# A change to a kernel

A Trainium2 kernel in Tile. Each change is traced through the code before it is run; then its result is given, and at the end why.

## The inputs

From the reference program:

~~~python
D_MODEL = 1024
BATCH = 1
SEQ = 256
DEPTH = 2
N_MEM = 256
EPS = 1e-6
MOBA_HEADS = 8
MOBA_HEAD_DIM = 64
MOBA_BLOCK = 256
MOBA_TOPK = 3
MOBA_Q_CHUNK = 64
A_WIDTH = MOBA_HEADS * MOBA_HEAD_DIM
POOL_WINDOWS = (2, 4, 8, 16)
POOL_GROUP = 128
POOL_WIDTH = POOL_GROUP * len(POOL_WINDOWS)
EV_IN = 3 * A_WIDTH + POOL_WIDTH
EV_MIX = A_WIDTH + POOL_WIDTH
SGU_GROUPS = 4
SGU_GROUP = 128
SGU_CHUNK = 128
SGU_WIDTH = SGU_GROUPS * SGU_GROUP
DN_HEADS = 4
DN_HEAD_DIM = 128
DN_WIDTH = DN_HEADS * DN_HEAD_DIM
DN_CONV = 4
DN_CHUNK = 64
OD_SPLITS = [2 * SGU_WIDTH, 2 * SGU_WIDTH + 3 * DN_WIDTH,
             2 * SGU_WIDTH + 4 * DN_WIDTH, 2 * SGU_WIDTH + 4 * DN_WIDTH + DN_HEADS]
OD_IN = 2 * SGU_WIDTH + 4 * DN_WIDTH + 2 * DN_HEADS
OD_MIX = SGU_WIDTH + DN_WIDTH
XATTN_HEADS = 4
XATTN_HEAD_DIM = D_MODEL // XATTN_HEADS
D_FF = 256 * ((8 * D_MODEL // 3 + 255) // 256)
FFN_CONV = 3
N_EVEN = (DEPTH + 1) // 2
N_ODD = DEPTH // 2
CHUNK = 64
Q_BLOCK = 128
N_GROUPS = 4
def setup_inputs(seed=0):
    out = dict(first_inputs(seed))
    for name, value in second_inputs(seed + 1).items():
        if name != "x":
            out[name + "_2"] = value
    return out
def setup_inputs(seed=0):
    import zlib
    import numpy as np
    out = dict(_drawn_inputs(seed))
    spreads = {}
    factors = {'mem_norm': 5.471,
     'norm_xattn': 6.283,
     'sgu_ln_g': 5.263,
     'sgu_ln_b': 5.908,
     'sgu_b': 4.267,
     'dn_norm_g': 4.935,
     'diff_lambda_2': 2.939,
     'diff_norm_g_2': 3.324,
     'mla_q_norm_g_2': 8.0,
     'mla_kv_norm_g_2': 5.213,
     'band_rel_bias_2': 4.903}
    for name, (base, spread) in spreads.items():
        noise = np.random.default_rng([zlib.crc32(name.encode()), seed]).standard_normal(out[name].shape)
        drawn = base * np.exp(spread * noise) if base else spread * noise
        out[name] = __import__('jax').numpy.asarray(drawn.astype(out[name].dtype))
    for name, factor in factors.items():
        out[name] = (out[name] * factor).astype(out[name].dtype)
    return out
~~~

## The kernel

This version passes the check below. Parts that the changes do not touch are left out, as marked.

~~~python
import math
from contextlib import ExitStack
import numpy as np
import concourse.bass as bass
import concourse.tile as tile
from concourse import mybir
F32 = mybir.dt.float32
F32R = mybir.dt.float32r
U32 = mybir.dt.uint32
AF = mybir.ActivationFunctionType
ALU = mybir.AluOpType
AX = mybir.AxisListType
PSUM = bass.MemoryType.PSUM
DRAM = bass.MemoryType.DRAM
P = 128
T = 256
D = 1024
KD = 8
EPS = 1e-6
# ... lines 20 to 23 left out
PIN = False
MOE_R = 4
MLP = 4
PINS = 3
# ... lines 28 to 33 stand in the diff
C0 = 1.5
FPOOL = True
PACE = ((18, 56), (6.1, 44), (2.1, 24), (12.1, 40), (2, 23), (10.1, 40), (0, 1))
DEBUG = False
def fm_units(w, tiles=2, cw=P):
# ... lines 39 to 56 left out
class Pack:
    def __init__(self):
        self.parts, self.at, self.n = [], {}, 0
    def add(self, name, a):
        a = np.asarray(a, np.float32).reshape(P, -1)
        self.at[name] = (self.n, a.shape[1])
        self.n += a.shape[1]
        self.parts.append(a)
# ... lines 65 to 160 left out
        aq, ak, av, qd, kvd, kr, cq, ck, cv, cqi, cki, cwi, dq, dk, dv = (w[:, p:q] for p, q in zip(cuts[:-1], cuts[1:]))
# ... lines 162 to 186 left out
def raw_in(pool, tag="raw"):
    return lambda: pool.tile([P, U], F32, tag=tag, name="raw")
class K:
    def __init__(self, tc, a, at, out, taps, plan, general):
        self.tc, self.nc, self.a, self.at, self.out, self.taps = tc, tc.nc, a, at, out, taps
# ... lines 192 to 196 left out
        self.held = [0, 0]
        self.room2 = self.seg = self.gated = 0
        self.on_pool = 0
        self.homes, self.raw_home = [], {}
# ... lines 201 to 207 left out
        self.bg = []
# ... lines 209 to 212 left out
    def dv(self, name, *args, n=256, rate=1.05, **kw):
        self.t_dve += 65 + rate * n
        self.last_dve = getattr(self.nc.vector, name)(*args, **kw)
        return self.last_dve
    def copy(self, out, in_, n, fast=False):
        ca, cd = 200 + 0.85 * n, 65 + (0.53 if fast else 1.05) * n
        if self.t_act + ca < self.t_dve + cd:
            self.last_copy = self.act(out, in_, AF.Copy, n=n)
        else:
            self.last_copy = self.dv("tensor_copy", out, in_, n=n, rate=0.53 if fast else 1.05)
# ... lines 223 to 228 left out
    def split(self, hi, lo, src, n, fast=False):
        self.copy(hi, src, n, fast)
        self.dv("tensor_tensor", lo, src, hi.bitcast(F32), op=ALU.subtract, n=n)
    def c(self, name, j=0, w=None):
        i = [name in at for at in self.at].index(True)
        o, n = self.at[i][name]
        return self.packs[i][:, o + j:o + (n if w is None else j + w)]
    def bank(self, *shape, name="ps"):
        return self.ps.tile([P, *shape], F32, tag="B", name=name)
    def load(self, key):
# ... lines 239 to 242 left out
        home = next(h for h in self.homes if (h[2] if self.dry else h[1]))
        raw = home[0]()
# ... lines 245 to 248 left out
    def spread(self, i):
        key, off, w = self.plan[i]
        raw = self.raws[key]
# ... lines 252 to 254 left out
        home = int(self.held[0] >= self.H and not self.dry)
        pool = self.whl2 if home else self.whl
        hi = pool.tile([P, 1024], F32R, tag="hi", name="hi")[:, :w]
# ... lines 258 to 286 left out
    def ahead(self, n):
        if not self.dry:
            self.loads()
            while self.sp < len(self.plan) and self.sp < self.ptr + n:
                key, off, _ = self.plan[self.sp]
                if key not in self.raws or off is not None and self.full():
# ... lines 293 to 300 left out
        self.gate = (self.last_act, self.last_dve)
# ... lines 302 to 305 left out
            self.raw_home[key][1] += self.raw_home[key][2]
    def loads(self, n=None):
        while self.ln < len(self.order) and self.order[self.ln][0] == self.seg and (
# ... lines 309 to 316 stand in the diff
        i = self.ptr
        self.ptr += 1
        key = (self.seg, *key)
        if self.dry:
            self.plan.append((key, off, w))
# ... lines 322 to 329 left out
        return i, self.pieces.pop(i)
    def done(self, i):
        key, off, w = self.plan[i]
        if off is None:
# ... lines 334 to 336 left out
    def run(self, items):
        for f in items:
            f()
    def fill(self, n=1):
        for _ in range(n):
            if self.bg:
                self.bg.pop(0)()
    def fm_items(self, key, x, evac, tiles=2, kt=KD):
        st = {}
# ... lines 346 to 361 left out
    def tm_mm(self, acc, w, x, blk, first, last):
        hi, lo = w
        xh, xl = (v[:, blk * P:(blk + 1) * P] for v in x)
        mm = self.nc.tensor.matmul
        mm(acc, xh, hi, start=first, stop=False)
        mm(acc, xl, hi, start=False, stop=False)
        self.last_mm = mm(acc, xh, lo, start=False, stop=last)
    def tm_items(self, name, x, cw, evac, kt=4):
        st = {}
        n = KD // 2
        def item(p):
            def f():
                if p == 0:
                    st["acc"] = [self.bank(cw, name="pstm") for _ in range(2)]
                i, ws = self.take((name, p // 2), (p % 2) * 2 * cw, 2 * cw)
                for b in range(2):
                    for k in range(2):
                        w = tuple(v[:, k * cw:(k + 1) * cw] for v in ws)
                        self.tm_mm(st["acc"][b], w, x(2 * p + k), b, p == 0 and k == 0, p == n - 1 and k == 1)
                    if p == n - 1:
                        if b == 1:
                            self.done(i)
                        evac(b, st["acc"][b])
                if p < n - 1:
                    self.done(i)
                self.tick()
            return f
        return [item(p) for p in range(n)]
    def full_items(self, name, x, ks, tail=4, mid=None):
        st = {}
# ... lines 392 to 427 left out
        ps = self.bank(T, name="psnr")[0:8]
# ... lines 429 to 438 left out
        st = {}
# ... lines 440 to 452 left out
    def lead_fm(self, name, x, evacs):
        st = {}
        def copy(b, acc):
            st[b] = self.jk.tile([P, 512], F32, tag="gy", name="ls")
            self.copy(st[b], acc, 512)
        def turn(b):
# ... lines 459 to 469 left out
    def gain(self, ap):
        g = self.gp.tile([P, D], F32, tag="gain", name="gain")
        self.nc.sync.dma_start(g, ap.partition_broadcast(P))
        return g
    def power(self, m, n=1):
        r = self.st.tile([P, 8], F32, tag="rs", name="rs")[:, :n]
        self.nc.gpsimd.tensor_tensor(r, m, self.mhalf[:, :n], op=ALU.pow)
        return r
    def rstd(self, ss, mul, n=1):
        m = self.st.tile([P, 8], F32, tag="ms", name="ms")[:, :n]
        self.nc.vector.tensor_scalar(m, ss, mul, EPS, op0=ALU.mult, op1=ALU.add)
        return self.power(m, n)
    def square(self, h, j, ss, junk=None):
# ... lines 483 to 485 left out
    def row_rstd(self, ss):
        m = self.st.tile([P, 1], F32, tag="m1", name="m1")
        self.nc.vector.tensor_scalar(m, ss[:, 0:1], ss[:, 1:2], EPS, op0=ALU.add, op1=ALU.add)
        return self.power(m)
    def norm_apply(self, h, b, r, g, shift, tm):
        out = []
        for j in range(2):
            s = slice(j * 512, (j + 1) * 512)
            xn = self.jk.tile([P, 512], F32, tag="xn", name="xn", bufs=2)
            self.dv("scalar_tensor_tensor", xn, h[:, s], r, g[:, s], op0=ALU.mult, op1=ALU.mult, n=512)
            if shift is not None:
                self.dv("tensor_tensor", xn, xn, shift[:, s], op=ALU.add, n=512)
            if tm is not None:
                self.split(tm[0][:, b, s], tm[1][:, b, s], xn, 512, fast=True)
            out.append(xn)
        return out
    def norm_turn(self, xns, b, dst):
        for j, xn in enumerate(xns):
            ps = self.bank(4, P, name="pst")
            for k in range(4):
                self.nc.tensor.transpose(ps[:, k, :], xn[:, k * P:(k + 1) * P], self.ident)
            hi, lo = (v[:, 4 * j:4 * j + 4, b * P:(b + 1) * P] for v in dst)
            self.split(hi, lo, ps, 512)
    def new_x(self, pool, tag):
        hi = pool.tile([P, KD, T], F32R, tag=tag + "h", name=tag + "h")
        lo = pool.tile([P, KD, T], F32R, tag=tag + "l", name=tag + "l")
        return hi, lo
    @staticmethod
    def get(x):
        hi, lo = x
        return lambda k: (hi[:, k, :], lo[:, k, :])
    def add_h(self, b, h, ps, gate=None):
        s = slice(h * 512, (h + 1) * 512)
        if gate is not None:
            t = self.jk.tile([P, 512], F32, tag=("gy", "junk")[h], name="gy")
# ... lines 521 to 523 left out
    def resid(self, end, g, gate=None, shift=None, tm=None, fill=1, pre=None, lead=None, room=True):
        if lead is not None and room:
            self.extra(3)
        self.lead = 0 if lead is None else 4
        xn = self.new_x(self.xp, "x")
        if lead is not None:
# ... lines 530 to 546 stand in the diff
                return self.norm_apply(self.h[b], b, r, g, shift, tm)
            out = self.norm_apply(hg[b], b, r, g, shift, tm)
            self.dv("tensor_scalar", self.h[b], hg[b], r1, None, op0=ALU.mult, n=D, rate=0.53)
            return out
        for b, h, ps in end:
# ... lines 552 to 554 left out
            self.square(self.h[b], h, ss[b], ps)
            if pre is not None:
                if (b, h) == (0, 0):
                    hg = self.yp.tile([P, 2, D], F32, tag="yh", name="hg")
                    hg = [hg[:, 0], hg[:, 1]]
                s = slice(h * 512, (h + 1) * 512)
                self.dv("tensor_tensor", hg[b][:, s], self.h[b][:, s], pre[:, s], op=ALU.mult, n=512)
                self.square(hg[b], h, ss2[b], ps)
        self.norm_turn(xns[0], 0, xn)
        xns[1] = apply(1)
        if lead is not None:
            lead[0]()
        else:
            self.fill(fill)
        self.norm_turn(xns[1], 1, xn)
        self.set_gate()
        if lead is not None:
# ... lines 572 to 575 left out
        return xn
    def resid_moe(self, end, gate):
        x = self.new_x(self.xp, "x")
        r = []
        def turn(b):
            self.norm_turn([self.h[b][:, j * 512:(j + 1) * 512] for j in range(2)], b, x)
        self.lead = 0
        for b in range(2):
            ss = self.st.tile([P, 2], F32, tag="ss", name="ss")
            for h in range(2):
                _, _, ps = next(end)
# ... lines 587 to 591 left out
        for _ in end:
# ... lines 593 to 595 left out
    def skew(self, heads, fill):
        n = len(heads)
        for s in range(n + 2):
            if 0 <= s - 1 < n:
                heads[s - 1][1]()
            if 0 <= s - 2 < n:
                heads[s - 2][3]()
            if s < n:
                heads[s][0]()
            if 0 <= s - 1 < n:
                heads[s - 1][2]()
            fill(s)
# ... lines 608 to 614 left out
        st = {}
# ... lines 616 to 645 left out
    def transposed(self, e, n):
        pt = self.bank(n * P, name="pspt")
# ... lines 648 to 652 left out
    def tri_heads(self, n, q, k, v, bias, y, y0, extra=None):
        yh, yl = y
        st = {}
# ... lines 656 to 675 left out
        pw = self.at1.tile([P, 4, P], F32, tag="pw", name="pw")
# ... lines 677 to 685 left out
        yh, yl = y = self.new_x(self.yp, "y")
# ... lines 687 to 714 left out
        self.bg = (self.fm_items(("ev_qk", 1), x, qe(1)) + self.fm_items(("ev_qk", 3), x, ke(1)) +
                   self.fm_items(("ev_p", 0), x, pool(0)) + self.fm_items(("ev_p", 1), x, pool(1)) + self.bg)
# ... lines 717 to 727 left out
    def cross(self, l, x, y, kv):
        nc = self.nc
        k, v = kv
        yh, yl = y
        q = self.at_.tile([P, KD, T], F32, tag="xq", name="xq", bufs=1)
# ... lines 733 to 760 left out
        items, end = self.full_items(f"xo{l}", self.get(y), list(range(KD)))
# ... lines 762 to 766 left out
        def fill(s):
            if s < 3:
                if s or l == 0:
                    self.run(qi[s + 1])
            elif s == 4:
                self.run(items[0:2])
            elif s == 5:
                self.run(items[2:4])
        self.skew([head(h) for h in range(4)], fill)
# ... lines 776 to 786 left out
    def ffn(self, up, down, x, conv=None, lead=False):
        acts = {}
        def pair(j):
            def evac(ps):
                if conv is not None:
# ... lines 792 to 798 left out
                hi = self.ff.tile([P, T], F32R, tag="fh", name="fh", bufs=8)
                lo = self.ff.tile([P, T], F32R, tag="fl", name="fl", bufs=8)
                if conv is not None and FPOOL:
                    self.nc.gpsimd.tensor_tensor(s, s, u, op=ALU.mult)
                    self.copy(hi, s, T, True)
                    self.nc.gpsimd.tensor_tensor(lo, s, hi.bitcast(F32), op=ALU.subtract)
                else:
                    self.dv("tensor_tensor", s, s, u, op=ALU.mult, n=T)
                    self.split(hi, lo, s, T, fast=True)
                acts[j] = (hi, lo)
            return evac if lead and j < 2 else self.fm_items((up, j), x, evac)
        items, end = self.full_items(down, lambda k: acts[k], list(range(22)), tail=3)
        n = 0
        if lead:
            self.lead_q = lambda ps, j: pair(j)(ps)
# ... lines 814 to 820 stand in the diff
        return end
    def odd_mix(self, x, y):
        nc, a = self.nc, self.a
        V = nc.vector
        yh, yl = y
        dn = self.dn
        z = lambda n: dn.tile([P, 2, 4], F32, tag=n, name=n)
        dt4 = lambda n, b, bufs=2: dn.tile([P, 4, P], F32, tag=n, name=f"{n}{b}", bufs=bufs)
# ... lines 829 to 832 left out
        sw = self.jk.tile([P, 4, P], F32, tag="gy", name="sgw")
        sb = self.jk.tile([P, 4, P], F32, tag="xn", name="sgb", bufs=2)
        nc.sync.dma_start(sw, a["sgu_w"].rearrange("p (g t) -> p g t", g=4))
        sr = self.gp.tile([P, 2, 512], F32, tag="gain", name="sgr")
        nc.sync.dma_start(sr, a["sgu_rows"][1:3].partition_broadcast(P))
        nc.sync.dma_start(sb.rearrange("p g t -> p (g t)"), a["sgu_rows"][0].partition_broadcast(P))
        gate, vn = {}, {}
        def gate_out(b, ps):
            gate[b] = dn.tile([P, 4, P], F32, tag="gate", name="gate", bufs=2)
            self.act(gate[b], ps.rearrange("p (h d) -> p h d", h=4), AF.Silu, n=512)
        self.lead_q = gate_out
        self.run(self.rest)
# ... lines 845 to 852 left out
        V.tensor_scalar(u1, e1, 1.0, None, op0=ALU.add)
        self.act(lg, u1, AF.Ln, n=8)
        V.tensor_scalar(beta, beta, 1.0, None, op0=ALU.add)
# ... lines 856 to 858 left out
        V.tensor_tensor(u1, u1, e1, op=ALU.mult)
        V.tensor_tensor(lg, lg, u1, op=ALU.mult)
        V.scalar_tensor_tensor(lg, xa, 0.0, lg, op0=ALU.max, op1=ALU.add)
# ... lines 862 to 882 left out
        gc, gr, qkm, XT, X, AT, dec, gt, A = ({} for _ in range(9))
# ... lines 884 to 912 left out
        items = [i for u in (2, 3, 0, 1, 4, 5) for i in self.fm_items(("od_qkv", u), x, conv(u))]
# ... lines 914 to 930 left out
        V.tensor_tensor(bk, beta, rk, op=ALU.mult)
# ... lines 932 to 1000 left out
        self.bg = (self.bg + self.tm_items("od_v", x, 512, sgu_v) + self.fm_items(("od_u", 0), x, sgu_u(0)) +
                   self.fm_items(("od_u", 1), x, sgu_u(1)) + [spatial] + out)
# ... lines 1003 to 1010 left out
        ps = self.bank(4, P, name="pst")
# ... lines 1012 to 1037 left out
        on = {}
# ... lines 1039 to 1096 left out
    def mix2(self, l, x, y):
        nc, a = self.nc, self.a
        V = nc.vector
        w = self.m2
        yh, yl = y
        at = self.at_
# ... lines 1103 to 1114 left out
        V.tensor_reduce(nlam, pr, axis=AX.X, op=ALU.add)
# ... lines 1116 to 1121 left out
        dv = w.tile([P, 2, 256], F32, tag="dv", name="dv")
# ... lines 1123 to 1130 left out
        qk = {n: tile2(n) for n in ("aq", "ak", "dq", "dk")}
        cqk = w.tile([P, 4, T], F32, tag="cqk", name="cqk")
        qk["cq"], qk["ck"] = cqk[:, 0:2], cqk[:, 2:4]
        qdT = w.tile([P, 3, T], F32, tag="qdT", name="qdT")
        def proj(i, n, scale=None):
            if scale is None:
                return self.fm_items((f"fm{l}", i), x, lambda ps: self.copy(qk[n], ps, 512))
            return self.fm_items((f"fm{l}", i), x, lambda ps: self.scaled(qk[n], ps, scale, 512))
# ... lines 1139 to 1141 left out
        ps = self.bank(2, T, name="pskr")
# ... lines 1143 to 1150 left out
        self.run(self.tm_items(f"dvwi{l}", x, 264, dvwi))
        def index(b, h0):
            def f():
# ... lines 1154 to 1158 left out
                rl = at.tile([P, 2, nk], F32, tag="ex", name="rl")
                self.act(rl, ps, AF.Relu, n=2 * nk)
                for j in range(2):
                    h = h0 + 4 * j
                    if h == 0:
                        self.dv("tensor_scalar", s, rl[:, j], wi[:, b, 0:1], None, op0=ALU.mult, n=nk, rate=0.53)
# ... lines 1165 to 1169 left out
        def top(b, r):
            def f():
# ... lines 1172 to 1175 left out
                if r == 7:
                    s = sc[0][:, cols[b]]
                    self.dv("tensor_scalar", s, s, -3e38, BIG, op0=ALU.not_equal, op1=ALU.mult, n=nk, rate=0.53)
            return f
        dve = [index(b, h) for b in range(2) for h in range(4)] + [top(b, r) for r in range(8) for b in range(2)]
        def lat(b, ps):
            ss = self.st.tile([P, 2], F32, tag="ss2", name="ss2")
            junk = self.jk.tile([P, 512], F32, tag="junk", name="junk")
# ... lines 1184 to 1190 stand in the diff
                    op1=ALU.mult, n=128)
            def turn():
                pt = self.bank(3, P, name="pst")
# ... lines 1194 to 1206 stand in the diff
        def bias_c(h):
# ... lines 1208 to 1214 stand in the diff
        ukv = w.tile([P, 512], F32, tag="dv", name="ukv")
        nc.sync.dma_start(ukv, a[f"ukv{l}"])
        q, k = qk["aq"], qk["ak"]
        dd = w.tile([P, 2, 2, 384], F32, tag="band", name="dd")
        st = {}
        def diff(h):
            hs = {}
            def s1():
                if h == 0:
                    st["po"] = self.bank(2, 256, name="pso")
                d = dd[:, h % 2]
                mn = self.st.tile([P, 4], F32, tag="mn4", name="mn4")
                sm = self.st.tile([P, 4], F32, tag="sm4", name="sm4")
                for c in range(2):
                    r = slice(64 * (h % 2) + 32 * c, 64 * (h % 2) + 32 * c + 32)
                    ps = self.bank(384, name="psl")
                    nc.tensor.matmul(ps[:, 0:P], q[r, h // 2, 0:P], k[r, h // 2, 0:P], start=True, stop=True)
                    nc.tensor.matmul(ps[:, P:384], q[r, h // 2, P:T], k[r, h // 2], start=True, stop=True)
                    for b in range(2):
                        n, m = cols[b].stop - cols[b].start, 2 * c + b
                        self.dv("tensor_tensor_reduce", d[:, c, cols[b]], ps[:, cols[b]], self.c(f"alibi{h}")[:, cols[b]],
                                1.0, 3e38, ALU.add, ALU.min, mn[:, m:m + 1], n=n)
                for c in range(2):
                    for b in range(2):
                        n, m = cols[b].stop - cols[b].start, 2 * c + b
                        self.act(d[:, c, cols[b]], d[:, c, cols[b]], AF.Exp, bias=mn[:, m:m + 1], scale=-1.0,
                                 accum_out=sm[:, m:m + 1], n=n)
                hs["d"], hs["sm"] = d, sm
            def s2():
                d, sm = hs["d"], hs["sm"]
                V.reciprocal(sm, sm)
                V.tensor_scalar(sm[:, 2:4], sm[:, 2:4], nlam[:, 0:1], None, op0=ALU.mult)
                for b in range(2):
                    n = cols[b].stop - cols[b].start
                    self.dv("tensor_scalar", d[:, 0, cols[b]], d[:, 0, cols[b]], sm[:, b:b + 1], None, op0=ALU.mult, n=n,
                            rate=0.53)
                    self.dv("scalar_tensor_tensor", d[:, 0, cols[b]], d[:, 1, cols[b]], sm[:, 2 + b:3 + b],
                            d[:, 0, cols[b]], op0=ALU.mult, op1=ALU.add, n=n)
            def s3():
                hs["pT"] = self.transposed(hs["d"][:, 0], 3)
            def s4():
                pT, po = hs["pT"], st["po"]
                vc = slice(64 * h, 64 * h + 64)
                nc.tensor.matmul(po[:, 0, vc], pT[:, 0:P], av[:, 0, vc], start=True, stop=True)
                nc.tensor.matmul(po[:, 1, vc], pT[:, P:T], av[:, 0, vc], start=True, stop=False)
                nc.tensor.matmul(po[:, 1, vc], pT[:, T:384], av[:, 1, vc], start=False, stop=True)
            return [s1, s2, s3, s4]
        kn = tile2("dq")
        qn, qr, bv = tile2("dk"), tile2("qi"), w.tile([P, 2, 256], F32, tag="cv", name="bv")
        def latent():
            pr = {}
            def uq_(i):
                def f():
                    ps = self.bank(2, T, name="psuq")
                    for j in range(2):
                        for kk in range(2):
                            c0 = (2 * i + j) * P
                            nc.tensor.matmul(ps[:, j], uq[:, kk, c0:c0 + P], qdT[:, kk], start=kk == 0, stop=kk == 1)
                    if i == 0:
                        self.scaled(qn, ps, -(96.0 ** -0.5), 512)
                    else:
                        self.dv("tensor_tensor", qr[:, 0], ps[:, 0], self.c("cosq"), op=ALU.mult, n=T)
                        self.dv("tensor_tensor", qr[:, 1], ps[:, 1], self.c("sinq"), op=ALU.mult, n=T)
                        self.dv("tensor_tensor", qr[:, 0], qr[:, 0], qr[:, 1], op=ALU.add, n=T)
                return f
            def ukv_():
                ps = self.bank(2, T, name="psukv")
                for j in range(2):
                    nc.tensor.matmul(ps[:, j], ukv[:, j * P:(j + 1) * P], qdT[:, 2], start=True, stop=True)
                self.copy(kn, ps, 512)
                ps = self.bank(2, T, name="psukv")
                for b in range(2):
# ... lines 1287 to 1299 stand in the diff
        ss = self.st.tile([P, 8], F32, tag="ss8", name="ss8")
        self.dv("tensor_tensor", sq, o8, o8, op=ALU.mult, n=512)
        self.dv("tensor_reduce", ss, sq, axis=AX.X, op=ALU.add, n=512)
        r8 = self.rstd(ss, 1.0 / 64, 8)
# ... lines 1304 to 1306 left out
        def turn_a():
            of = o8.rearrange("p (b h) d -> p b (h d)", b=2)
            ps = self.bank(2, T, name="pst")
            for b in range(2):
                for j in range(2):
                    nc.tensor.transpose(ps[:, j, b * P:(b + 1) * P], of[:, b, j * P:(j + 1) * P], self.ident)
            self.split(yh[:, 0:2], yl[:, 0:2], ps, 512)
# ... lines 1314 to 1316 left out
        def fill(s):
            if s == O8:
                turn_a()
            if s in (0, 2) and items:
                items.pop(0)()
        self.skew(self.tri_heads(4, qn, kn, bv, lambda h: chunk, y, 2, rope), fill)
        self.run(items)
        return end
    def ada_work(self):
        nc, a = self.nc, self.a
        V = nc.vector
        self.mod = [self.dp.tile([6, D], F32, name=f"mod{l}") for l in range(2)]
        cs = self.cp.tile([P, KD], F32, name="cs")
        nc.sync.dma_start(cs, a["c"])
        e = self.cp.tile([P, KD], F32, name="ce")
        self.act(e, cs, AF.Exp, scale=-1.0, n=8)
        V.tensor_scalar(e, e, 1.0, None, op0=ALU.add)
        V.reciprocal(e, e)
        V.tensor_tensor(cs, cs, e, op=ALU.mult)
        hold = {}
        mc = self.mc = self.cp.tile([P, 48], F32, name="modc")
# ... lines 1338 to 1377 left out
    def pace(self, phase):
# ... lines 1379 to 1381 left out
        units, items = PACE[phase]
        self.rate = units / items
# ... lines 1384 to 1396 left out
        for _ in range(n):
# ... lines 1398 to 1407 left out
    def route_w(self):
# ... lines 1409 to 1416 left out
        ps = self.bank(64, name="pssw")
        nc.tensor.matmul(ps, self.ones, ws.rearrange("p k c -> p (k c)"), start=True, stop=True)
        self.sw = m.tile([P, 8], F32, tag="swr", name="swr")
        nc.vector.tensor_reduce(self.sw, ps.rearrange("p (k c) -> p c k", k=KD), axis=AX.X, op=ALU.add)
    def route(self, x, r2):
        nc, a, m = self.nc, self.a, self.mo
        V = nc.vector
        ps = self.narrow(self.w_rt, x)
# ... lines 1425 to 1431 left out
        for r in range(2):
# ... lines 1433 to 1440 left out
            oh.append(o)
            mx.append(v)
        g1, g2 = t1("g1"), t1("g2")
        V.tensor_tensor(g2, mx[1], mx[0], op=ALU.subtract)
        self.act(g2, g2, AF.Exp, n=2)
        V.tensor_scalar(g1, g2, 1.0, None, op0=ALU.add)
        V.reciprocal(g1, g1)
        V.tensor_tensor(g2, g2, g1, op=ALU.mult)
        sel = t8("sel")
        comb, pos = (self.mo.tile([P, 2, 8], F32, tag=n, name=n) for n in ("comb", "pos"))
        V.tensor_tensor(comb, oh[0], b8(g1), op=ALU.mult)
        V.tensor_tensor(t, oh[1], b8(g2), op=ALU.mult)
        V.tensor_tensor(comb, comb, t, op=ALU.add)
        V.tensor_tensor(sel, oh[0], oh[1], op=ALU.add)
        ps = self.bank(2, 8, name="pspos")
# ... lines 1456 to 1458 left out
        V.tensor_tensor(pos, ps[:, 0:2], sel, op=ALU.mult)
        V.tensor_scalar(pos, pos, -1.0, None, op0=ALU.add)
# ... lines 1461 to 1464 left out
        self.comb, self.pos = comb, pos
    def experts(self, off, gate, base):
        nc, a, m = self.nc, self.a, self.mo
        acc = [[self.bank(512, name="acc") for _ in range(2)] for _ in range(2)]
        pos = self.pos
        if off:
# ... lines 1471 to 1514 stand in the diff
            for i in range(2):
                ps = self.bank(512, name="psup")
                for p in range(4):
                    n, ws = self.take(("m13", e, j, i, p // 2), (p % 2) * 1024, 1024)
                    for kk in range(2):
                        k = 2 * p + kk
                        hi, lo = (w[:, kk * 512:(kk + 1) * 512] for w in ws)
                        f, z = k == 0, k == KD - 1
                        nc.tensor.matmul(ps, gh[:, k], hi, start=f, stop=False)
                        nc.tensor.matmul(ps, gl[:, k], hi, start=False, stop=False)
                        nc.tensor.matmul(ps, gh[:, k], lo, start=False, stop=z)
                    self.done(n)
                pg.append(ps)
                if i == 0:
                    s = self.jk.tile([P, 512], F32, tag="xn", name="s", bufs=2)
# ... lines 1530 to 1535 left out
        def turn(act, j, s):
            ps = self.bank(4, P, name="psst")
            for k in range(4):
                nc.tensor.transpose(ps[:, k], s[:, k * P:(k + 1) * P], self.ident)
            self.split(act[0][:, 4 * j:4 * j + 4], act[1][:, 4 * j:4 * j + 4], ps, 512)
        def down(e, act):
            py = [self.bank(512, name="psy") for _ in range(2)]
            for k in range(28):
                n, (hi, lo) = self.take(("m2", e, k // 2), (k % 2) * 1024, 1024)
                for h in range(2):
                    c = slice(h * 512, h * 512 + 512)
                    f, z = k == 0, k == 27
                    nc.tensor.matmul(py[h], act[0][:, k], hi[:, c], start=f, stop=False)
# ... lines 1549 to 1555 stand in the diff
            for h in range(2):
                g = self.jk.tile([P, 512], F32, tag=("gy", "junk")[h], name="gy")
                self.dv("scalar_tensor_tensor", g, py[h], sw, gate[:, h * 512:h * 512 + 512], op0=ALU.mult, op1=ALU.mult,
                        n=512)
                self.split(y[:, h, 0], y[:, h, 1], g, 512, fast=True)
            return y
        def scatter(e, y):
            pt = state[e][2]
            for b in range(2):
                for h in range(2):
                    for i in range(2):
                        nc.tensor.matmul(acc[b][h], pt[:, b * P:(b + 1) * P], y[:, h, i], start=e == 0 and i == 0,
                                         stop=e == 7 and i == 1, skip_group_check=True)
        self.LP = MLP
        pm = picks(0)
        if not off:
            self.set_gate()
        gather(0, pm)
        late = None
        for e in range(8):
            act = prev = None
            def mid():
                nonlocal act
                if prev is not None:
                    if act is None:
                        act = m.tile([P, 2, 28, P], F32R, tag="act", name="act")
                        act = (act[:, 0], act[:, 1])
                    turn(act, *prev)
            for j in range(7):
                prev = (j, up(e, j, mid))
# ... lines 1586 to 1597 stand in the diff
        for b in range(2):
            for h in range(2):
                c = slice(h * 512, h * 512 + 512)
                self.dv("tensor_tensor", hn[:, b, c], acc[b][h], base[b][:, c], op=ALU.add, n=512)
        return [hn[:, b] for b in range(2)], gain
    def pool(self, name, bufs=1, **kw):
        return self.tc.tile_pool(name=name, bufs=bufs, reuse_waits="tile", **kw)
    def norm_first(self, h, b, g, dst, shift=None):
        ss = self.st.tile([P, 2], F32, tag="ss", name="ss")
        for j in range(2):
            self.square(h, j, ss)
        self.norm_turn(self.norm_apply(h, b, self.row_rstd(ss), g, shift, None), b, dst)
    def first(self):
        nc, a = self.nc, self.a
        nc.sync.dma_start(self.h[0], a["x"][0:P, :])
        g = self.gain(a["gains"][1])
# ... lines 1614 to 1616 left out
        mt = self.yp.tile([P, 2, D], F32, tag="yh", name="memt")
        gm = self.yp.tile([P, D], F32, tag="yl", name="memg")
        for b in range(2):
            nc.sync.dma_start(mt[:, b], a["mem"][b * P:(b + 1) * P, :])
        nc.sync.dma_start(gm, a["gains"][0].partition_broadcast(P))
# ... lines 1622 to 1626 left out
        kd = self.dp.tile([P, KD, T], F32, name="kd")
        vd = self.dp.tile([P, 2, D], F32, name="vd")
# ... lines 1629 to 1633 left out
        for l in range(2):
            with ExitStack() as kvs:
                if l == 0:
                    xn = self.new_x(self.xp, "x")
# ... lines 1638 to 1651 left out
                if l == 0:
# ... lines 1653 to 1656 left out
                    items, end = self.full_items("ev_o", self.get(y), list(range(KD)))
                    self.run(items)
                    xn = self.resid(end, g, fill=2)
                else:
                    y = self.new_x(self.yp, "y")
                    with self.pool("dn") as self.dn:
                        end = self.odd_mix(self.get(xn), y)
                        g = self.gain(a["gains"][4])
                        xn = self.resid(end, g, lead=self.lead_of("xql1"), room=False)
# ... lines 1666 to 1679 left out
                if l == 0:
                    xn = self.resid(end, g, fill=3)
                else:
                    kvs.close()
                    xn = self.resid(end, g, lead=self.lead_of("upl1"))
# ... lines 1685 to 1688 left out
                with self.pool("ff", 2) as self.ff:
                    if l == 0:
                        g = self.gain(a["gains"][2])
                        end = self.ffn(f"up{l}", f"dn{l}", self.get(xn), f"conv{l}")
                        xn = self.resid(end, g, lead=lambda x: self.lead_tm("od_g", x, 512, lambda b, ps: self.lead_q(b, ps)))
                    else:
                        pre = self.yp.tile([P, D], F32, tag="yl", name="pre")
# ... lines 1696 to 1703 left out
                        end = self.ffn(f"up{l}", f"dn{l}", self.get(xn), f"conv{l}", lead=True)
                        sh, gs = (self.mod_row(0, j) for j in range(2))
                        xn = self.resid(end, gs, shift=sh, pre=pre, lead=self.lead_acv(0))
                self.pace(2 + 2 * l)
            self.taph(f"h{l}c" if l == 0 else "x2")
        return xn
    def lead_acv(self, l):
        return lambda x: self.lead_tm(f"acv{l}", x, 512, lambda b, ps: self.lead_q(b, ps))
    def second(self, xn):
        nc, a = self.nc, self.a
        with ExitStack() as ctx:
# ... lines 1715 to 1718 left out
            for l in range(2):
                gm = self.mod_row(l, 2)
                y = self.new_x(self.yp, "y")
                if l == 0:
                    sh, gs = (self.mod_row(l, j) for j in (3, 4))
                with self.pool("att", 2) as self.at_, self.pool("m2") as self.m2:
                    end = self.mix2(l, self.get(xn), y)
                if l == 1:
                    consts.close()
                    self.adx.close()
                    m = self.mo = enter(self.pool("moe"))
# ... lines 1730 to 1738 stand in the diff
                    xn = self.resid(end, gs, gm, sh, lead=self.lead_of("w13l"))
                self.taph(f"x{l}a")
                gf = self.mod_row(l, 5)
                if l == 0:
                    with self.pool("ff", 2) as self.ff:
                        self.pace(5)
                        end = self.ffn("w13", "w2", self.get(xn), lead=True)
                        self.ada(100)
                        sh, gs = (self.mod_row(1, j) for j in range(2))
                        xn = self.resid(end, gs, gf, sh, lead=self.lead_acv(1))
# ... lines 1749 to 1756 stand in the diff
                        rv = nc.values_load(self.top[P - 1:P, 0:1], min_val=0, max_val=256)
# ... lines 1758 to 1764 stand in the diff
    def last(self, hn, g):
        for b in range(2):
            ss = self.st.tile([P, 2], F32, tag="ss", name="ss")
            for j in range(2):
                self.square(hn[b], j, ss)
            r = self.row_rstd(ss)
            for j in range(2):
                s = slice(j * 512, (j + 1) * 512)
                o = self.jk.tile([P, 512], F32, tag="xn", name="o", bufs=2)
                self.dv("scalar_tensor_tensor", o, hn[b][:, s], r, g[:, s], op0=ALU.mult, op1=ALU.mult, n=512)
                if self.out is not None:
# ... lines 1776 to 1780 left out
def body(tc, a, at, out, plan=None, taps={}, general=True):
    nc = tc.nc
    k = K(tc, a, at, out, taps, plan, general)
    R, k.H, k.LP = RHL
    with ExitStack() as ctx:
# ... lines 1786 to 1789 left out
        k.homes.append([raw_in(pool("wraw", R)), R, 1])
        k.whl = pool("whl", k.H)
        k.ps = pool("ps", 8, space=PSUM)
        k.dp = ctx.enter_context(tc.tile_pool(name="dram", bufs=1, space=DRAM))
        k.st = pool("stat", 4)
        k.gp = pool("gain")
# ... lines 1796 to 1798 left out
        k.xp = pool("xn")
        k.yp = pool("y")
        k.jk = pool("junk")
        k.packs = [k.cp.tile([P, a["c0pk"].shape[1]], F32, name="c0"), None, None]
        k.ident = k.c("ident")
# ... lines 1804 to 1809 left out
        with k.pool("const1") as k.cp1:
            k.packs[1] = k.cp1.tile([P, a["cpk"].shape[1]], F32, name="cpk")
            xn = k.first()
# ... lines 1813 to 1822 left out
def kernel(**inputs):
    from concourse.bass_utils import run_bass_kernel_spmd
    arrays, at = prep(inputs)
# ... lines 1826 to 1830 left out
~~~

## The check

Each version is built for the chip and then run in the instruction-level simulator with its race detector on. The run must end, and the outputs must be finite and agree with the reference within bounds. A version can fail by a data race, a semaphore race, a deadlock, NaN or inf, wrong values, a read of memory that it has not written, or a refusal by the build. The simulator fills memory that was never written with NaN and refuses most reads of bytes that still belong to an earlier tile. Tile gives a tile its slot at its first write; tiles of one tag take their slots in the order in which the code first writes them, while other ready work may be reordered; a deadlock over slots is found when the kernel is built.

## Change 1, to the kernel above

~~~diff
--- before.py
+++ after.py
@@ -28,6 +28,7 @@
 POOL_LEAD = 2
 N0 = 3
 MEML = True
+FLAG = 4
 SUMD = 1
 LAT = 0
 O8 = 0
@@ -309,8 +310,8 @@
                 any(h[1] for h in self.homes)) and (n is None or self.ln < n):
             self.load(self.order[self.ln])
             self.ln += 1
-    def home(self, make, n=1, again=1):
-        self.homes.insert(len(self.homes) if again else 0, [make, n, again])
+    def home(self, *homes):
+        self.homes = [list(h) for h in homes] + self.homes
         if not self.dry:
             self.loads()
     def take(self, key, off, w):
@@ -530,17 +531,18 @@
             lead = lead(self.get(xn))
         xns = {}
         ss = [self.st.tile([P, 2], F32, tag="ss", name="ss") for _ in range(2)]
-        ss2 = [self.st.tile([P, 2], F32, tag="ssp", name="ssp") for _ in range(2)]
+        ss2 = [self.st.tile([P, 2], F32, tag="ssp", name="ssp") for _ in range(2 if pre is not None else 0)]
         hg = {}
         def stats(b):
-            r = self.row_rstd(ss[b])
             if pre is None:
-                return r, None
-            t = self.st.tile([P, 2], F32, tag="tp", name="tp")
-            self.nc.vector.tensor_scalar(t, ss2[b], r, r, op0=ALU.mult, op1=ALU.mult)
-            r2 = self.row_rstd(t)
-            self.nc.vector.tensor_tensor(r2, r2, r, op=ALU.mult)
-            return r2, r
+                return self.row_rstd(ss[b]), None
+            V = self.nc.vector
+            m = self.st.tile([P, 2], F32, tag="tp", name="tp")
+            V.tensor_scalar(m[:, 0:1], ss[b][:, 0:1], ss[b][:, 1:2], EPS, op0=ALU.add, op1=ALU.add)
+            V.scalar_tensor_tensor(m[:, 1:2], m[:, 0:1], EPS, ss2[b][:, 0:1], op0=ALU.mult, op1=ALU.add)
+            V.tensor_tensor(m[:, 1:2], m[:, 1:2], ss2[b][:, 1:2], op=ALU.add)
+            r = self.power(m, 2)
+            return r[:, 1:2], r[:, 0:1]
         def apply(b):
             r, r1 = stats(b)
             if pre is None:
@@ -814,7 +816,7 @@
             self.run(self.rest)
         for j in range(2 if lead else 0, 22):
             self.run(pair(j))
-            while n < min(j - 2, len(items)):
+            while n < min(j - FLAG, len(items)):
                 items[n]()
                 n += 1
         self.run(items[n:])
@@ -1184,7 +1186,7 @@
             self.act(junk[:, 0:256], ps[:, 0:256], AF.Square, scale=1.0 / 16, accum_out=ss[:, 0:1], n=256)
             self.act(junk[:, 256:384], ps[:, 256:384], AF.Square, scale=P ** -0.5, accum_out=ss[:, 1:2], n=128)
             r = self.rstd(ss, 1.0, 2)
-            xq = at.tile([P, 384], F32, tag="e", name="xq", bufs=3)
+            xq = at.tile([P, 384], F32, tag="bc", name="xq")
             self.dv("scalar_tensor_tensor", xq[:, 0:256], ps[:, 0:256], r[:, 0:1], self.c(f"qg{l}"), op0=ALU.mult,
                     op1=ALU.mult, n=256)
             self.dv("scalar_tensor_tensor", xq[:, 256:384], ps[:, 256:384], r[:, 1:2], self.c(f"kg{l}"), op0=ALU.mult,
@@ -1194,13 +1196,14 @@
                 for j in range(3):
                     nc.tensor.transpose(pt[:, j], xq[:, j * P:(j + 1) * P], self.ident)
                 self.copy(qdT[:, :, b * P:(b + 1) * P], pt, 384)
-            self.bg.insert(1, turn)
+            turns.append(turn)
+        turns = []
         for f in (proj(5, "dq", -0.125) + proj(6, "dk") + proj(1, "cq", -0.125) + proj(2, "ck")):
             f()
             for _ in range(3):
                 if dve:
                     dve.pop(0)()
-        self.bg = proj(3, "aq", -(32.0 ** -0.5)) + proj(4, "ak")
+        self.bg = self.tm_items(f"lat{l}", x, 384, lat)
         k3 = lambda s: (self.fill(1), self.run([dve.pop(0) for _ in range(min(2, len(dve)))]))
         self.skew(self.tri_heads(4, qk["dq"], qk["dk"], dv, lambda h: band[:, h], y, 6), k3)
         self.run(dve)
@@ -1208,7 +1211,7 @@
             t = at.tile([P, 384], F32, tag="bc", name="bc")
             nc.gpsimd.tensor_tensor(t, self.c(f"alibi{h}"), sc[0], op=ALU.add)
             return t
-        self.bg += self.tm_items(f"lat{l}", x, 384, lat)
+        self.bg += proj(3, "aq", -(32.0 ** -0.5)) + proj(4, "ak")
         self.skew(self.tri_heads(4, qk["cq"], qk["ck"], cv, bias_c, y, 4), lambda s: self.fill(1))
         uq = w.tile([P, 2, 512], F32, tag="cqk", name="uq")
         nc.sync.dma_start(uq, a[f"uq{l}"].rearrange("p (k c) -> p k c", k=2))
@@ -1287,13 +1290,11 @@
                     nc.tensor.matmul(ps[:, b], qdT[:, 2, b * P:(b + 1) * P], ukv[:, 256:512], start=True, stop=True)
                 self.copy(bv, ps, 512)
             return [uq_(0), uq_(1), ukv_]
-        if LAT:
-            self.bg += latent()
-        else:
-            self.fill(100)
-            self.bg = latent()
+        self.fill(100)
+        self.run(turns)
+        self.bg = latent()
         items, end = self.full_items(f"wo{l}", self.get(y), [6, 7, 4, 5, 0, 1, 2, 3], tail=4)
-        self.skew([diff(h) for h in range(4)], lambda s: self.fill((1 + LAT) if s < 2 else 3) if s < 3 else self.run([items.pop(0)]) if s < 5 else None)
+        self.skew([diff(h) for h in range(4)], lambda s: self.fill(1) if s < 3 else self.run([items.pop(0)]) if s < 5 else None)
         o8 = w.tile([P, 8, 64], F32, tag="aq", name="o8")
         self.copy(o8, st["po"].rearrange("p b (h d) -> p (b h) d", h=4), 512)
         sq = at.tile([P, 8, 64], F32, tag="ex", name="sq")
@@ -1471,44 +1472,42 @@
             pos = m.tile([P, 2, 8], F32, tag="pos2", name="pos2")
             nc.vector.tensor_scalar(pos, self.pos, -float(off), None, op0=ALU.add)
         state = {}
-        def picks(e0):
-            pm = self.gp.tile([P, 2, 2, 2, P], F32, tag="gain", name="pm")
+        def picks(e):
+            pm = self.gp.tile([P, 2, 2, P], F32, tag="gain", name="pm")
+            for i in (1, 0):
+                for b in range(2):
+                    p = pos[:, b, e:e + 1]
+                    if i:
+                        self.dv("tensor_scalar", pm[:, 1, b], self.c("iota"), p, self.r_moe[b], op0=ALU.is_equal,
+                                op1=ALU.mult, n=P, rate=0.53)
+                    else:
+                        self.dv("tensor_scalar", pm[:, 0, b], self.c("iota"), p, None, op0=ALU.is_equal, n=P, rate=0.53)
+            return pm
+        def gather(e, pm):
+            x = self.yp.tile([P, 2, KD, P], F32R, tag="yh", name="gx")
+            for k in range(0, KD, 4):
+                ps = self.bank(4, P, name="psg")
+                t = self.jk.tile([P, 4, P], F32, tag="xn", name="gt", bufs=2)
+                for kk in range(4):
+                    for b in range(2):
+                        nc.tensor.matmul(ps[:, kk], self.h[b][:, (k + kk) * P:(k + kk + 1) * P], pm[:, 1, b],
+                                         start=b == 0, stop=b == 1)
+                for kk in range(4):
+                    self.dv("tensor_scalar", t[:, kk], ps[:, kk], self.mc[:, 32 + k + kk:33 + k + kk],
+                            self.mc[:, 24 + k + kk:25 + k + kk], op0=ALU.mult, op1=ALU.add, n=P)
+                self.split(x[:, 0, k:k + 4], x[:, 1, k:k + 4], t, 512, fast=True)
+            pf = pm[:, 0]
+            pt = m.tile([P, T], F32R, tag="pt", name="pt", bufs=2)
+            ps = self.bank(T, name="pspt")
             for b in range(2):
-                for j in range(2):
-                    p = pos[:, b, e0 + j:e0 + j + 1]
-                    self.dv("tensor_scalar", pm[:, 1, b, j], self.c("iota"), p, self.r_moe[b], op0=ALU.is_equal,
-                            op1=ALU.mult, n=P, rate=0.53)
+                nc.tensor.transpose(ps[:, b * P:(b + 1) * P], pf[:, b], self.ident)
+            self.copy(pt, ps, T)
+            pw = self.bank(1, name="pspw")
             for b in range(2):
-                for j in range(2):
-                    p = pos[:, b, e0 + j:e0 + j + 1]
-                    self.dv("tensor_scalar", pm[:, 0, b, j], self.c("iota"), p, None, op0=ALU.is_equal, n=P, rate=0.53)
-            return pm
-        def gather(e0, pm):
-            gh, gl = (v.rearrange("p k (j s) -> p k j s", j=2) for v in self.new_x(self.yp, "y"))
-            for k in range(0, KD, 2):
-                ps = self.bank(2, 2 * P, name="psg")
-                t = self.jk.tile([P, 2, 2 * P], F32, tag="xn", name="gx", bufs=2)
-                for kk in range(2):
-                    for b in range(2):
-                        nc.tensor.matmul(ps[:, kk], self.h[b][:, (k + kk) * P:(k + kk + 1) * P],
-                                         pm[:, 1, b].rearrange("p j s -> p (j s)"), start=b == 0, stop=b == 1)
-                for kk in range(2):
-                    self.dv("tensor_scalar", t[:, kk], ps[:, kk], self.mc[:, 32 + k + kk:33 + k + kk],
-                            self.mc[:, 24 + k + kk:25 + k + kk], op0=ALU.mult, op1=ALU.add, n=T)
-                self.split(gh[:, k:k + 2], gl[:, k:k + 2], t.rearrange("p k (j s) -> p k j s", j=2), 512, fast=True)
-            pf = pm[:, 0]
-            for j in range(2):
-                pt = m.tile([P, T], F32R, tag="pt", name="pt", bufs=3)
-                ps = self.bank(T, name="pspt")
-                for b in range(2):
-                    nc.tensor.transpose(ps[:, b * P:(b + 1) * P], pf[:, b, j], self.ident)
-                self.copy(pt, ps, T)
-                pw = self.bank(1, name="pspw")
-                for b in range(2):
-                    nc.tensor.matmul(pw, pf[:, b, j], self.comb[:, b, e0 + j:e0 + j + 1], start=b == 0, stop=b == 1)
-                sw = m.tile([P, 1], F32, tag="sw", name="sw", bufs=4)
-                nc.vector.tensor_copy(sw, pw)
-                state[e0 + j] = (gh[:, :, j], gl[:, :, j], pt, sw)
+                nc.tensor.matmul(pw, pf[:, b], self.comb[:, b, e:e + 1], start=b == 0, stop=b == 1)
+            sw = m.tile([P, 1], F32, tag="sw", name="sw", bufs=2)
+            nc.vector.tensor_copy(sw, pw)
+            state[e] = (x[:, 0], x[:, 1], pt, sw)
         def up(e, j, mid):
             gh, gl, _, _ = state[e]
             pg = []
@@ -1549,7 +1548,7 @@
                     nc.tensor.matmul(py[h], act[1][:, k], hi[:, c], start=False, stop=False)
                     nc.tensor.matmul(py[h], act[0][:, k], lo[:, c], start=False, stop=z)
                 self.done(n)
-                if k == 5 and e % 2 == 1 and e < 7:
+                if k == 5 and e < 7:
                     gather(e + 1, pm)
             sw = state[e][3]
             y = m.tile([P, 2, 2, 512], F32R, tag="y", name="y")
@@ -1586,12 +1585,11 @@
                 if late is not None:
                     scatter(*late)
                     late = None
-            if e % 2 == 1 and e < 7:
+            if e < 7:
                 pm = picks(e + 1)
             mid()
             if e == 7:
-                gain = self.yp.tile([P, D], F32, tag="yl", name="gain")
-                nc.sync.dma_start(gain, a["fin_g"][0].partition_broadcast(P))
+                gain = self.gain(a["fin_g"][0])
             late = (e, down(e, act))
         scatter(*late)
         hn = (self.yp if off else self.xp).tile([P, 2, D], F32, tag="yh" if off else "xh", name="hn")
@@ -1730,9 +1728,8 @@
                     early = m.tile([P, 56 * P], F32, tag="act", name="early")
                     early = [early[:, i * U:(i + 1) * U] for i in range(3)] + [m.tile([P, U], F32, tag="y", name="early")]
                     more = enter(self.pool("wraw2", MOE_R, side="right"))
-                    self.home(raw_in(more), MOE_R)
-                    for v in early:
-                        self.home(lambda v=v: v, 1, 0)
+                    self.homes.append([lambda: early[3], 1, 0])
+                    self.home(*((lambda v=v: v, 1, 0) for v in early[:3]), (raw_in(more), MOE_R, 1))
                     self.route_w()
                     x, self.r_moe = self.resid_moe(end, gm)
                 else:
@@ -1749,8 +1746,8 @@
                     self.pace(6)
                 else:
                     self.route(self.get(x), self.r_moe)
-                    for n in "hl":
-                        self.home(raw_in(self.xp, "x" + n))
+                    self.homes += [[raw_in(*v), 1, 1] for v in ((self.xp, "xh"), (self.xp, "xl"), (self.yp, "yl"))]
+                    self.home()
                     h, g = self.experts(0, gf, self.h)
                     self.last(h, g)
                     if self.general:
@@ -1758,7 +1755,7 @@
                         with self.tc.If(rv > P):
                             self.seg += 1
                             self.gated = 0
-                            del self.homes[-2:]
+                            del self.homes[-3:-1]
                             h, g = self.experts(P, gf, h)
                             self.last(h, g)
                 self.taph(f"x{l}b")
~~~

### Trace

1. The diff, hunk by hunk.
 - `FLAG = 4` is a new constant.
 - `home(*homes)` now prepends a batch of homes.
 - `resid.stats` packs two means in a `tp` tile and calls `power(m, 2)`; the `ssp` tiles are made only with `pre`.
 - `ffn`: `j - 2` becomes `j - FLAG` (tags `fh`, `fl`, bufs 8).
 - `lat`: `xq` moves from tag `e` (bufs=3) to tag `bc` of `at_`, and `turn` goes to a list `turns`.
 - `mix2`: `lat` items come before `aq`/`ak`; `turns` run after `fill(100)`; `latent()` follows, and the `diff` skew fills 1 per step.
 - `experts`: one expert per `picks`/`gather`; `gx` in `yh`, `pm` in `gain`, `pt` and `sw` with 2 bufs.
 - `down` and the expert loop gather for every `e < 7`; the final gain uses `self.gain`.
 - `second`: home order changes, `yl` becomes a home, and the deletion is `[-3:-1]`.

2. `home` and `FLAG`. `self.homes = [list(h) for h in homes] + self.homes` makes mutable lists, which the count updates need. In `ffn`, after pair j, items 0..j-5 have been issued. At j=10 acts 6..10 remain, and pair 11 makes six live; at j=21 acts 17..21 remain. Six is within bufs=8, and `self.run(items[n:])` finishes the tail. This closes.

3. `stats`. Let S be the mean square, S2 the weighted one and m0 = S+EPS. The old value was (S2/m0+EPS)^-1/2 · m0^-1/2 = (S2+EPS·m0)^-1/2. The new `m[:, 1:2]` is m0·EPS + ss2[0] + ss2[1], the same quantity. Both columns of `m` are written before `power` reads them. All operands are [P,1] or [P,2] fp32 in SBUF, and the power stays on GpSimd as before. `ss2` is indexed only under `pre is not None`. Equal.

4. When does `lat` run? `self.bg = self.tm_items(f"lat{l}", x, 384, lat)` holds n = KD//2 = 4 items. The dq skew has n+2 = 6 steps, and `k3` calls `self.fill(1)` in each. Items 0, 1, 2, 3 therefore run at steps 0..3. Item 3 (p = n-1) calls `evac(b, ...)` for b=0 and b=1, so `lat(0)` and `lat(1)` both run inside the dq skew.

5. Slots of `bc`. `mix2` has `at = self.at_`, opened as `self.pool("att", 2)`. `xq = at.tile([P, 384], F32, tag="bc", name="xq")` and `t = at.tile([P, 384], F32, tag="bc", name="bc")` both give no `bufs`, so the tag has 2 slots.
 - xq(b=0) takes slot 0 at its first `scalar_tensor_tensor`.
 - xq(b=1) takes slot 1.
 - Both are read by `nc.tensor.transpose(pt[:, j], xq[:, ...], self.ident)` in `turn`, and a slot is released only after all its accessors.

6. Where are those reads? `turns.append(turn)` only stores them, and the only call is `self.run(turns)`, after `self.fill(100)`, after the cq skew. The cq skew itself uses `bias_c`, once per head, and each call writes a new `bc` tile with `nc.gpsimd.tensor_tensor(t, self.c(f"alibi{h}"), sc[0], op=ALU.add)`. `bias_c(0)` is therefore the third `bc` tile, with both slots held by `xq` tiles whose last readers come later in the code. The body of `tri_heads` is left out; whether it calls the bias while building the heads or inside them, the call precedes `self.run(turns)`.

7. Can the scheduler escape by hoisting the `turn` transposes? They need xq, which is written, the identity, and `pt = self.bank(3, P, name="pst")`. Every bank has `tag="B"` in `self.ps` with 8 slots. Tiles of one tag are first written in code order, so `pst` cannot be first written before the B tiles of the cq heads. Among those is `pt = self.bank(n * P, name="pspt")` of `transposed(e, n)`, which holds the transposed probabilities of a cq head. That tile is first written from `e`, and `e` needs the logits with the bias.

8. The chain for cq head 0:
 - bc(0) waits for release of an `xq` slot;
 - that release waits for a `turn` transpose into `pst`;
 - `pst` waits its turn behind head 0's `pspt`;
 - `pspt` waits for head 0's softmax;
 - the softmax waits for bc(0).

 This is a closed cycle. Eight banks do not break it, because first-write order holds the tag even when slots are free. The former code put `xq` in tag `e` with 3 bufs and `turn` into `self.bg` by `insert(1, turn)`, so the transposes ran as fill work with no such dependency on `bc`.

9. Could the lat items be delayed past the `bias_c` calls? `self.bg` is assigned afresh before the dq skew, and `fill` pops index 0, so the lat items are the first four popped. The `aq`/`ak` items are appended only after that skew. No line moves `turns` earlier. The cycle stands.

10. The remaining order in `mix2`. The fills of the cq skew drain the `aq`/`ak` projections, then `turns` write `qdT`, and only then does `latent()` read it. The three latent items run one per step at s=0, 1, 2, and wo items follow at s=3, 4. `qn`, `kn` and `bv` are written before the last `tri_heads`. This order is sound as code.

11. `experts` lifetimes. gather(e+1) is called in `down(e)` at k=5, after `up(e, 6)` has read gx(e), so one `yh` slot suffices. pt(e) is read by the late scatter during the ups of e+1, before pt(e+2) is written; two slots suffice. sw(e) is read after sw(e+1) is written and before sw(e+2); two suffice. pm(e+1) is written after gather(e) has read pm(e). The final gain takes the `gain` tag after gather(7), the last reader of pm(7).

12. `gather` shapes. `ps` is [P,4,128] fp32 = 2 KiB, one bank. Each kk group closes (b=0 start, b=1 stop) before the next starts. The Trainium skill's PSUM page says a starting matmul clears the written-bits of the bank but leaves the data, so closed columns keep their sums. `mc` columns run 24..31 and 32..39 of 48. `t` and the slices of `x` are both [P,4,128].

13. Homes. After `home(...)` the list is e0, e1, e2, more, wraw, e3; then xh, xl, yl are added. `[-3:-1]` removes xh, where the first pass's hn lives, and xl, and keeps yl, which no printed line of `experts` now uses. `home` calls `loads`, which fills every free home at once, so early[3] can be loaded well before the first `y` of `down(0)`. No fault is found here.

14. Ranking. The only fault found is the `bc` cycle of steps 5 to 8. It depends on the tag's slot count and the code order of first writes, so it holds on every schedule, and it is met when the kernel is built, before any value is computed. The forecast is a slot deadlock at build.

Verdict before the run: it deadlocks (chance of passing: 7 in 100).

### Result

The version deadlocked.

~~~text
DeadlockException: Deadlock detected!
Tile modrow_10551 (needed by I-10552, InstDMACopy from kernel.py::1407) is waiting for a slot of tag 'gate' of pool 'mods' (bufs=1); all of that tag's slots are held by modrow_9003.
Tile uq_9980 (needed by I-9981, InstDMACopy from kernel.py::1217) is waiting for a slot of tag 'cqk' of pool 'm2' (bufs=1); all of that tag's slots are held by cqk_9042.
Tile bc_9764 (needed by I-9765, InstTensorTensor from kernel.py::1212) is waiting for a slot of tag 'bc' (without tag= or offset=, a tile's tag is its name) of pool 'att' (bufs=2); all of that tag's slots are held by xq_9721, xq_9738.
Tile hi_10280 (needed by I-10282, InstActivation from kernel.py::212) is waiting for a slot of tag 'hi' (without tag= or offset=, a tile's tag is its name) of pool 'whl' (bufs=5); all of that tag's slots are held by hi_10134, hi_10165, hi_10217, hi_9880, hi_9934.
Tile raw_10476 (needed by I-10477, InstDMACopy from kernel.py::246) is waiting for a slot of tag 'raw' (without tag= or offset=, a tile's tag is its name) of pool 'wraw' (bufs=4); all of that tag's slots are held by raw_10215, raw_10348, raw_10358, raw_10466.
If the tiles on a line above must be live at the same time, raise bufs= for their tag or give some of them another tag.
  line 1824, in kernel: plan = program(shapes, at, None)[1]
  line 1817, in program: with tile.TileContext(nc) as tc:
~~~

## Trying a fix

Steps 5 to 8 found this: bc_9764, written at kernel.py::1212, waits while xq_9721 and xq_9738 hold both `bc` slots of `att`. This repair reads both `xq` tiles before `bias_c` writes; running `turns` there needs no extra slot, unlike a tag of its own.

~~~diff
--- before.py
+++ after.py
@@ -1208,4 +1208,5 @@
         self.skew(self.tri_heads(4, qk["dq"], qk["dk"], dv, lambda h: band[:, h], y, 6), k3)
         self.run(dve)
+        self.run(turns)
         def bias_c(h):
             t = at.tile([P, 384], F32, tag="bc", name="bc")
@@ -1292,5 +1293,4 @@
             return [uq_(0), uq_(1), ukv_]
         self.fill(100)
-        self.run(turns)
         self.bg = latent()
         items, end = self.full_items(f"wo{l}", self.get(y), [6, 7, 4, 5, 0, 1, 2, 3], tail=4)
~~~

All four `lat` items run in the six steps of the dq skew, so `turns` holds both closures when it now runs. Their `pst` banks come before those of the cq heads, both `xq` slots become free, and `qdT` is ready long before `latent()`. No memory is added. The remaining risk is a second fault in the expert or home changes that the build never reached. Chance of passing: 82 in 100.

The patched version passed the check.

The pass confirms that calling `turns` before `bias_c` cures the fault, and the check met no second fault in the expert or home changes; the patched version was not run on a chip. The patch keeps the tag `bc` and the early lat items. It gives up only the late place of the transposes in code order. A separate tag for `xq` is another place to mend, at the price of more SBUF.

## Why change 1 failed

The deciding rule is the check's statement that tiles of one tag are first written in the order in which the code writes them. It fixes `bias_c(0)` as the third `bc` tile. It also bars the escape of hoisting a stored `turn`, whose `pst` bank shares tag `B` with the banks of the cq heads.

Before the change, `xq` had tag `e`, so in the printed lines only the tiles of `bias_c` used `bc`, and `self.bg.insert(1, turn)` made each `turn` fill work.

On a chip. The build stops while the instructions are being ordered, so no program exists and nothing reaches a chip.

The trace in hindsight. The forecast was right. Steps 5 to 8 decided it, and the run bears out step 9: the lat items did run before the first `bc` write.

The softmax and `pspt` links of steps 7 and 8 rest on the left-out body of `tri_heads`; the message is consistent with them but does not print them. Step 2's one item per activation rests on the left-out `full_items`, and step 13's claim about loading on the partly left-out `load`.

The first run stopped at build and did not test steps 2, 3 and 10 to 13. The patched version passed with those hunks in place, which supports them together but proves none alone. In step 10 the place of `turns` has changed: `qdT` is now written before the cq skew. The other four waiting tiles in the message needed no patch of their own, so they were downstream of the `bc` wait.

To carry over. When a tile moves into another tag and its last read is deferred, count the first writes of that tag between its write and that read. If they exceed the free slots, check whether the other tiles of the tag are released in time to serve them. If not, check whether the read can run earlier despite the first-write order of its own output tag.
